# A change to a kernel

A Trainium2 kernel in raw Bass. Each change is traced through the code before it is run; then its result is given, and at the end why.

## The inputs

From the reference program:

~~~python
D_MODEL = 1024
BATCH = 1
SEQ = 256
DEPTH = 2
GRID_W = 64
CTX_LEN = 256
N_MIXERS = 2
N_HEADS = 16
HEAD_DIM = D_MODEL // N_HEADS
NA_KH = 8
NA_KW = 16
NA_QCB = NA_KW
NA_KCB = 2 * NA_KW
WA_KV_HEADS = 4
WA_GROUPS = N_HEADS // WA_KV_HEADS
WA_WINDOW = 128
WA_BLOCK = 128
D_FF = 2816
FFN_RES = 0.5
ROPE_BASE = 10000.0
N_MOD = 9
ALPHA = (2 * DEPTH) ** 0.25
BETA = (8 * DEPTH) ** -0.25
LN_EPS = 1e-5
NEG_INF = -1e30
N_NA_LAYERS = (DEPTH + 1) // 2
N_WA_LAYERS = DEPTH // 2
EPS = 1e-6
FFN_DIM = 1408
Q_BLOCK = 128
SB_HEADS = 4
SB_HEAD_DIM = 64
SB_WIDTH = SB_HEADS * SB_HEAD_DIM
ML_HEADS = 4
ML_HEAD_DIM = 128
ML_WIDTH = ML_HEADS * ML_HEAD_DIM
ML_CHUNK = 128
ML_CONV = 4
ML_FORGET_BIAS_LO = 3.0
ML_FORGET_BIAS_HI = 6.0
MLA_HEADS = 4
MLA_NOPE = 64
MLA_ROPE = 32
MLA_QK = MLA_NOPE + MLA_ROPE
MLA_V = 64
MLA_WIDTH = MLA_HEADS * MLA_V
MLA_Q_RANK = 256
MLA_KV_RANK = 128
ROPE_THETA = 10000.0
N_BRANCH = 3
N_IN = sum(w for _, w in SEGMENTS)
_drawn_inputs = setup_inputs
def setup_inputs(seed=0):
    out = dict(first_inputs(seed))
    for name, value in second_inputs(seed + 1).items():
        if name != "x":
            out[name + "_2"] = value
    return out
def setup_inputs(seed=0):
    import zlib
    import numpy as np
    out = dict(_drawn_inputs(seed))
    spreads = {}
    factors = {'b_mod': 4.81,
     'na_rpb': 8.0,
     'wa_sinks': 8.0,
     'ffn1_norm_2': 4.368,
     'mix_norm_2': 3.165,
     'ml_conv_b_2': 50.69,
     'ml_out_norm_2': 7.252,
     'mla_q_norm_2': 8.0,
     'mla_kv_norm_2': 8.0,
     'mla_q_gain_2': 8.0,
     'mla_k_gain_2': 8.0,
     'ffn2_norm_2': 5.486}
    for name, (base, spread) in spreads.items():
        noise = np.random.default_rng([zlib.crc32(name.encode()), seed]).standard_normal(out[name].shape)
        drawn = base * np.exp(spread * noise) if base else spread * noise
        out[name] = __import__('jax').numpy.asarray(drawn.astype(out[name].dtype))
    for name, factor in factors.items():
        out[name] = (out[name] * factor).astype(out[name].dtype)
    return out
~~~

## The kernel

This version passes the check below. Parts that the changes do not touch are left out, as marked.

~~~python
from contextlib import ExitStack
import numpy as np
import concourse.bass as bass
from concourse import mybir
P = 128
D = 1024
KC = D // P
S = 256
T2 = 2 * S
FF = 2816
HALF = FF // 2
FC = HALF // P
FF2 = 1408
NH = 16
HD = 64
GRID_W = 64
# ... lines 17 to 22 left out
START_CHUNKS = 2 * KC
# ... lines 24 to 26 left out
QK = 96
# ... lines 28 to 37 left out
        self.sem, self.name, self.book, self.n = sem, name, book, 0
    def up(self, label=None):
        self.n += 1
        if label is not None:
            self.book[(self.name, label)] = self.n
        return self.sem, 1
    def here(self):
        return self.sem, self.n
    def at(self, *label):
        label = label[0] if len(label) == 1 else label
        if (self.name, label) not in self.book:
            self.book.setdefault("missing", set()).add((self.name, label))
        return self.sem, self.book.get((self.name, label), 1)
def columns(*widths):
    at, out = 0, {}
# ... lines 53 to 58 left out
CONSTW, N_CONSTW = columns(("rope_cos", S), ("rope_sin", S))
# ... lines 60 to 63 left out
VEC2, N_VEC2 = columns(("ffn1_norm", KC), ("mix_norm", KC), ("ffn2_norm", KC), ("b_sbq", 2), ("b_sbk", 2),
                       ("b_mlqk", 8), ("b_mlo", 4), ("b_cq", 2), ("b_ckv", 1), ("b_kr", 1), ("b_gates", 24),
                       ("conv_w", 32), ("conv_b", 8), ("ml_gain", 4), ("q_norm", 2), ("kv_norm", 1),
                       ("q_gain", 1), ("k_gain", 1))
# ... lines 68 to 73 left out
        at, n = cols[name]
# ... lines 75 to 128 left out
    phases = {}
    def ffn(name, arrays, at, halves):
        for half in range(halves):
# ... lines 132 to 152 left out
    for ph in phases.values():
        ph.u0 = u
        u += ph.n
    return phases
def build(nc, A, book):
    phases = plan()
# ... lines 159 to 161 left out
    def sb(name, shape, dt=F32, scope=ctx, ahead=0):
        if ahead:
            scope.enter_context(nc.sbuf_tensor("ahead_of_" + name, [P, ahead // 4], F32))
        return scope.enter_context(nc.sbuf_tensor(name, shape, dt))
    def sem(name):
        return ctx.enter_context(nc.semaphore(name))
    def tally(name):
        return Tally(sem(name), name, book)
    banks = ctx.enter_context(nc.psum_tensor("banks", [P, 8, 512], F32))
    raw = [sb(f"raw{i}", [P, FC * 256]) for i in range(2)]
    whi = [sb(f"whi{i}", [P, FC * 256], F32R) for i in range(2)]
    wlo = [sb(f"wlo{i}", [P, FC * 256], F32R) for i in range(2)]
    h = sb("h", [P, KC, T2])
    squares = sb("squares", [P, 2, T2])
    sums = sb("sums", [P, 2, T2])
    scaled = sb("scaled", [P, 2, T2])
    full_u = sb("full_u", [P, 2, T2])
    rstd = sb("rstd", [P, T2])
    var = sums[:, 0]
    k1 = sb("k1", [P, N_CONST1])
    small = sb("small", [P, 160])
    v2 = sb("v2", [P, 2, N_VEC2])
    vX1 = sb("vX1", [P, KC])
    vX0 = sb("vX0", [P, KC])
# ... lines 186 to 192 left out
    vS1 = sb("vS1", [P, 7, KC, 2], scope=block1)
    vS0 = sb("vS0", [P, 7, KC, 2], scope=block1)
# ... lines 195 to 197 left out
    uhi = sb("uhi", [P, KC, T2], F32R, scope=block1)
    ulo = sb("ulo", [P, KC, T2], F32R, scope=block1)
# ... lines 200 to 257 left out
    def c(name):
        table, cols = next((t, n) for t, n in ((k1, CONST1), (window_tables, CONSTW), (k2, CONST2)) if name in n)
        at, n = cols[name]
        return table[:, at:at + n]
    def vec2(l, name, k=0, n=1):
        at = VEC2[name][0] + k
# ... lines 264 to 268 left out
    product = sem("product_done")
    evicted = sem("product_evicted")
# ... lines 271 to 286 left out
    f_silu, f_hi, f_split = sem("ffn_silu_done"), sem("ffn_hidden_hi_done"), sem("ffn_hidden_split_done")
    PE_, ACT_, DVE_, POOL_ = tally("pe_step"), tally("act_step"), tally("dve_step"), tally("pool_step")
    f_scaled, f_full = sem("ffn_gate_scaled"), sem("ffn_hidden_done")
    vec2_loaded = sem("block2_vectors_loaded")
    N_INPUTS, N_BLOCK2 = 2, 3
    def plus(x, k, it):
        return x if it is None else x + k * it
# ... lines 294 to 299 left out
    after_norm = [ph for name, ph in phases.items() if name.endswith((".in0", ".q", ".z"))]
    split_early = {ph.u0 + 1 for ph in after_norm}
    def split_hi(act, u, it=None, early=False):
        if u >= n_units or (it is None and u in split_early and not early):
            return
        act.wait_ge(landed[u % 2], plus(16 * (u // 2 + 1), 16, it))
        if u >= 2:
            act.wait_ge(product, plus(2 * (u - 1), 4, it))
        act.copy(whi[u % 2][:, 0:unit_size[u]], raw[u % 2][:, 0:unit_size[u]]).then_inc(hi_done, 1)
    def split_lo(dve, u, it=None, early=False):
        if u >= n_units or (it is None and u in split_early and not early):
            return
        n = unit_size[u]
        dve.wait_ge(hi_done, plus(u + 1, 2, it))
        dve.tensor_tensor(wlo[u % 2][:, 0:n], raw[u % 2][:, 0:n], whi[u % 2][:, 0:n].bitcast(F32),
                          ALU.subtract).then_inc(lo_done, 1)
# ... lines 316 to 318 left out
    def split_hi_piece(act, u, piece):
        a = split_piece(u, piece)
        if piece == 0:
            act.wait_ge(landed[u % 2], 16 * (u // 2 + 1))
            act.wait_ge(product, 2 * (u - 1))
        ins = act.copy(whi[u % 2][:, a], raw[u % 2][:, a])
        if piece:
            ins.then_inc(hi_done, 1)
        else:
            ins.then_inc(*ACT_.up(("first half hi", u)))
    def split_lo_piece(dve, u, piece):
        a = split_piece(u, piece)
        if piece:
            dve.wait_ge(hi_done, u + 1)
        else:
            dve.wait_ge(*ACT_.at("first half hi", u))
        ins = dve.tensor_tensor(wlo[u % 2][:, a], raw[u % 2][:, a], whi[u % 2][:, a].bitcast(F32), ALU.subtract)
        if piece:
            ins.then_inc(lo_done, 1)
        else:
            ins.then_inc(*DVE_.up(("first half lo", u)))
    def split_lo_half(dve, u, piece):
        a = split_piece(u, piece)
        dve.wait_ge(hi_done, u + 1)
        ins = dve.tensor_tensor(wlo[u % 2][:, a], raw[u % 2][:, a], whi[u % 2][:, a].bitcast(F32), ALU.subtract)
        if piece:
# ... lines 345 to 352 stand in the diff
        if pairs:
            with e.Fori(0, pairs) as it:
                for j in range(2):
                    one(ph.u0 + first + j, 2 * it + (first + j), it)
        for i in range(first + 2 * pairs, ph.n):
            one(ph.u0 + i, i, None)
    def start_unit(pe, u, it=None, per=2):
        pe.wait_ge(lo_done, plus(u + 1, per, it))
        if u >= 2:
            pe.wait_ge(evicted, plus(u - 1, per, it))
    def bank(u, half):
        return 2 * (u % 2) + half
    def cols(t, u, k, a, b):
        return t[u % 2][:, k * 256 + a:k * 256 + b]
    def feature_major(pe, u, half, chunks, x_hi, x_lo, T, out=None, arrived=None):
        out = banks[:, bank(u, half), 0:T] if out is None else out
        for n, k in enumerate(chunks):
            if arrived is not None:
                pe.wait_ge(*arrived(k))
            w_hi, w_lo = cols(whi, u, k, half * P, half * P + P), cols(wlo, u, k, half * P, half * P + P)
            pe.matmul(out, w_hi, x_hi[:, k, 0:T], start=(n == 0), stop=False)
            pe.matmul(out, w_hi, x_lo[:, k, 0:T], start=False, stop=False)
            mm = pe.matmul(out, w_lo, x_hi[:, k, 0:T], start=False, stop=(n == len(chunks) - 1))
        return mm
    def chunk_product(pe, u, half, k, x_hi, x_lo, T):
        out = banks[:, bank(u, half), 0:T]
        w_hi, w_lo = cols(whi, u, k, half * P, half * P + P), cols(wlo, u, k, half * P, half * P + P)
# ... lines 380 to 386 left out
        w_hi, w_lo = cols(whi, u, k, half * P, half * P + P), cols(wlo, u, k, half * P, half * P + P)
# ... lines 388 to 400 left out
        for cc in range(4, KC):
# ... lines 402 to 407 left out
        for bank_, summed, last, ready, name in (
                (4 + 2 * part, sums[:, 0, a:b], h[:, KC - 1, a:b], h_ready(s, KC - 1, part), "mean"),
                (5 + 2 * part, sums[:, 1, a:b], squares[:, (KC - 1) % 2, a:b], ACT_.at("sq", s, KC - 1, part), "means")):
# ... lines 411 to 428 left out
    def first_two_units_pe(pe, ph, s):
        u0, u1 = ph.u0, ph.u0 + 1
        first_latents_pe(pe, u0, s)
        start_unit(pe, u1)
        for half in range(2):
            part_unit(pe, u1, half, KC, uhi, ulo, 0)
        for k in range(KC):
            pe.wait_ge(*DVE_.at("u", s, k, 1))
            for half in range(2):
                mm = part_product(pe, u0, half, k, uhi, ulo, 1, k == 0, k == KC - 1)
                if k == KC - 1:
# ... lines 440 to 447 stand in the diff
            for v in (u,):
                for half in range(2):
                    out = banks[:, bank(v, half), 0:T]
                    w_hi, w_lo = (cols(t, v, k, half * P, half * P + P) for t in (whi, wlo))
                    pe.matmul(out, w_hi, x_hi[:, k, 0:T], start=(k == 0), stop=False)
                    pe.matmul(out, w_hi, x_lo[:, k, 0:T], start=False, stop=False)
                    mm = pe.matmul(out, w_lo, x_hi[:, k, 0:T], start=False, stop=(k == KC - 1))
                    if k == KC - 1:
                        mm.then_inc(product, 1)
            if s == 7 and k >= SQUARES_BEHIND:
                square_mean_pe(pe, k - SQUARES_BEHIND)
        if s == 7:
            for k in range(KC - SQUARES_BEHIND, KC):
                square_mean_pe(pe, k)
# ... lines 462 to 472 left out
    MOD_FIRST = {"L0.ffn0.in0": 16, "L0.ffn0.out0": 32, "L0.ffn0.in1": 44, "L0.q": 60, "L0.k": 64, "L0.ffn1.in0": 72,
# ... lines 474 to 476 left out
    def mod_load(pool, n, it=None):
# ... lines 478 to 481 left out
        first = MOD_FIRST[name]
# ... lines 483 to 490 left out
    def mod_products(dve, n, it=None, source=None, ready=None):
        source_of_start = source is not None
        source = mod_slot[:, n % 2] if source is None else source
        ready = (mod_landed[n % 2], plus(16 * ((n - START_CHUNKS) // 2 + 1), 32, it)) if ready is None else ready
# ... lines 495 to 569 left out
        at = VEC1["b_mod"][0] + n
# ... lines 571 to 604 left out
        first, last = chunks[0] * KC, (chunks[-1] + 1) * KC
        mv = mods[:].rearrange("p l m v -> p (l m) v")[:, first:last]
        at = VEC1["b_mod"][0]
        bias = v1[:, at + first:at + last].rearrange("p (m o) -> p m o", o=1)
# ... lines 609 to 649 left out
        for cc in range(KC):
# ... lines 651 to 657 left out
    def squares_act(act, s, T, source, ccs):
        for cc in ccs:
            act.wait_ge(*source(cc))
# ... lines 661 to 676 stand in the diff
            else:
# ... lines 678 to 700 stand in the diff
        else:
# ... lines 702 to 719 stand in the diff
            if ready is not None:
                act.wait_ge(*ready(cc))
            x = h[:, cc] if src is None else src(cc)
            chunk_input_act(act, s, T, cc, scale, shift, x_hi, x)
    def chunk_input_act(act, s, T, cc, scale, shift, x_hi, x):
# ... lines 725 to 732 left out
        act.activation(full_u[:, cc % 2, 0:S], x[:, 0:S], ACT.Identity, scale=scale(cc, 0),
                       bias=shift(cc, 0)).then_inc(*ACT_.up(("full", s, cc)))
    def full_ctx_pool(pool, s):
        for cc in range(KC):
# ... lines 737 to 745 left out
    def low_dve(dve, s, T, cc, x_hi, x_lo):
        dve.wait_ge(*ACT_.at("full", s, cc))
        if T == T2:
            dve.wait_ge(*POOL_.at("full", s, cc))
        dve.tensor_tensor(x_lo[:, cc, 0:T], full_u[:, cc % 2, 0:T], x_hi[:, cc, 0:T].bitcast(F32),
                          ALU.subtract).then_inc(*DVE_.up(("u", s, cc)))
    def normed(cc):
        return (scaled, full_u)[cc // 2 % 2][:, cc % 2]
    def low2_dve(dve, s, l, name, cc, x_hi, x_lo):
        dve.wait_ge(*ACT_.at("u hi", s, cc))
        dve.scalar_tensor_tensor(x_lo[:, cc, 0:S], normed(cc)[:, 0:S], vec2(l, name, cc),
                                 x_hi[:, cc, 0:S].bitcast(F32), ALU.mult, ALU.subtract)\
            .then_inc(*DVE_.up(("u", s, cc)))
    def residual_pool(pool, s, T):
        if s < 5:
# ... lines 761 to 767 stand in the diff
            else:
                pool.tensor_scalar(h[:, cc, 0:T], h[:, cc, 0:T], gA[:, s - 1, cc:cc + 1],
                                   bA[:, s - 1, cc:cc + 1], ALU.mult, ALU.add).then_inc(*POOL_.up(("h", s, cc)))
    def last_evicted(ph):
        return lambda cc: (DVE_.at("half of last unit", ph.u0) if cc == KC - 2 else (evicted, ph.u0 + cc // 2 + 1))
# ... lines 773 to 779 left out
    def add_part_dve(dve, s, cc, part, gated_by, ready):
        a, b = PARTS[part]
        u, half = out_of(s).u0 + cc // 2, cc % 2
# ... lines 783 to 787 left out
        ins = dve.scalar_tensor_tensor(h[:, cc, a:b], banks[:, bank(u, half), a:b], gated_by(cc, part),
# ... lines 789 to 799 left out
        dve.tensor_scalar(var[:, a:b], var[:, a:b], 0.0, None, ALU.max).then_inc(*DVE_.up(("var", s, part)))
# ... lines 801 to 817 left out
        u0 = out_of(s).u0
        split_lo(dve, u0 + 3)
        for cc in range(4, KC):
# ... lines 821 to 823 left out
        for cc in range(4):
# ... lines 825 to 829 left out
        for cc in range(2):
# ... lines 831 to 855 left out
        for cc in range(5, KC):
# ... lines 857 to 874 left out
        for cc in ccs:
# ... lines 876 to 929 left out
        u0 = out_of(s).u0
# ... lines 931 to 938 left out
        for cc in (4, 5, 6):
# ... lines 940 to 944 left out
        for cc in range(2):
# ... lines 946 to 950 left out
        for cc in range(3, KC):
# ... lines 952 to 963 left out
        for cc in ccs:
# ... lines 965 to 967 left out
        before = None if cc <= 4 else part
        pool.wait_ge(*h_ready(s, cc, part))
        if cc == 0:
            pool.tensor_copy(sums[:, 0, a:b], h[:, 0, a:b]).then_inc(*POOL_.up(("sum", s, cc, part)))
# ... lines 972 to 989 left out
    def norm_in_parts_pool(pool, s):
        for cc in range(4):
            part_sums_pool(pool, s, cc, None)
        for cc in (4, 5, 6):
            part_sums_pool(pool, s, cc, 0)
        part_sums_pool(pool, s, 4, 1)
        for cc in range(KC):
# ... lines 997 to 1001 left out
        for cc in range(KC):
            part_full_pool(pool, s, cc, 1)
        T = T2 if s < 4 else S
        for cc in range(KC):
            for part in range(T // S):
                pool.wait_ge(*ACT_.at("u hi", s, cc, part))
                pool.wait_ge(*POOL_.at("full", s, cc, part))
            pool.tensor_scalar(h[:, cc, 0:T], h[:, cc, 0:T], gA[:, s - 1, cc:cc + 1],
                               bA[:, s - 1, cc:cc + 1], ALU.mult, ALU.add).then_inc(*POOL_.up(("h", s, cc)))
    def scale1(s):
# ... lines 1012 to 1040 stand in the diff
        act.activation(u2hi[:, cc, 0:S], h[:, cc, 0:S], ACT.Identity, scale=vec2(l, name, cc))\
            .then_inc(*ACT_.up(("u hi", s, cc)))
    def folded_lo_dve(dve, s, cc):
        l, name = FOLDED[s]
        dve.wait_ge(*ACT_.at("u hi", s, cc))
        dve.scalar_tensor_tensor(u2lo[:, cc, 0:S], h[:, cc, 0:S], vec2(l, name, cc),
                                 u2hi[:, cc, 0:S].bitcast(F32), ALU.mult, ALU.subtract)\
            .then_inc(*DVE_.up(("u", s, cc)))
# ... lines 1049 to 1057 left out
    def first_z_units_pe(pe, l, s):
        u0 = phases[f"M{l}.z"].u0
        for u, x_hi, x_lo, ready in ((u0, yhi, ylo, "first"), (u0 + 1, u2hi, u2lo, "u")):
            start_unit(pe, u)
            for k in range(KC):
                pe.wait_ge(*DVE_.at(ready, s, k))
                for half in range(2):
                    mm = chunk_product(pe, u, half, k, x_hi, x_lo, S)
# ... lines 1066 to 1072 stand in the diff
            dve.wait_ge(product, 2 * u0 + half + 1)
# ... lines 1074 to 1115 stand in the diff
            if cc == 5:
                first_z_dve(dve, l)
            if cc < KC:
                if cc >= 4:
# ... lines 1120 to 1125 left out
    def norm2_act(act, s, l, name, x_hi):
        rstd_act(act, s, S, False)
        for cc in range(KC):
            act.wait_ge(*DVE_.at("n", s, cc))
            act.activation(x_hi[:, cc, 0:S], normed(cc)[:, 0:S], ACT.Identity, scale=vec2(l, name, cc))\
                .then_inc(*ACT_.up(("u hi", s, cc)))
            if cc in (4, 5):
                split_hi_piece(act, TAKES[s].u0 + 2, cc - 4)
    seen, at = {}, 0
    for name, ph in phases.items():
        if ".in" in name:
            seen[name] = at
# ... lines 1138 to 1202 stand in the diff
            f = seen[name] + u - ph.u0
            if T == T2 or u == ph.u0:
                split_hi(act, u + 1, it)
            act.wait_ge(product, plus(2 * u + 1, 4, it))
            if u >= 2:
                act.wait_ge(evicted, plus(u - 1, 2, it))
            act.activation(buf["a"][:, u % 2, 0:T], banks[:, bank(u, 0), 0:T], ACT.Silu).then_inc(f_silu, 1)
            if T == S and (it is not None or u + 1 < ph.u0 + ph.n):
                split_hi(act, u + 2, it)
            act.wait_ge(evicted, plus(u + 1, 2, it))
            act.copy(buf["hi"][:, i, 0:T], buf["full"][:, u % 2, 0:T]).then_inc(f_hi, 1)
        sweep(act, ph, one, 2 if T == S else 0)
    def ffn_in_dve(dve, name, T, buf):
        ph = phases[name]
        def one(u, i, it):
# ... lines 1218 to 1224 left out
            dve.tensor_tensor(buf["full"][:, u % 2, 0:T], buf["a"][:, u % 2, 0:T], banks[:, bank(u, 1), 0:T],
                              ALU.mult).then_inc(evicted, 1)
# ... lines 1227 to 1229 left out
            dve.tensor_tensor(buf["lo"][:, i, 0:T], buf["full"][:, u % 2, 0:T],
                              buf["hi"][:, i, 0:T].bitcast(F32), ALU.subtract).then_inc(f_split, 1)
# ... lines 1232 to 1236 left out
    def ffn_out_pe(pe, name, T, buf, s=None):
        ph, before = phases[name], seen[name.replace("out", "in")]
# ... lines 1239 to 1246 left out
    def out_pe(pe, name, T, x_hi, x_lo, arrived, s=None):
        ph = phases[name]
# ... lines 1249 to 1261 left out
    def out_act(act, name, s=None, T=None):
        ph = phases[name]
        if name not in ("M0.wo", "M1.wo"):
            split_hi(act, ph.u0 + 1)
        for i in range(ph.n):
# ... lines 1267 to 1283 left out
                    split_hi(act, TAKES[s].u0 + 1, early=True)
                continue
            if i < ph.n - 1:
                squares_act(act, s, T, last_evicted(ph), (2 * i, 2 * i + 1))
# ... lines 1288 to 1297 stand in the diff
        for i in range(2 if s in (1, 2, 3, 4) else ph.n):
            u = ph.u0 + i
            if i or name not in ("M0.wo", "M1.wo"):
                split_lo(dve, u + 1)
# ... lines 1302 to 1307 stand in the diff
                if ready is not None:
                    dve.wait_ge(*ready(cc))
                for kind, a, b in kinds(T):
                    ins = dve.scalar_tensor_tensor(h[:, cc, a:b], banks[:, bank(u, half), a:b], gated_by(cc, kind),
                                                   h[:, cc, a:b], ALU.mult, ALU.add)
                if half == 0 and i == ph.n - 1:
                    ins.then_inc(*DVE_.up(("half of last unit", ph.u0)))
# ... lines 1315 to 1335 left out
    def gate1(s):
        return lambda cc, kind: vG[:, s, cc, kind:kind + 1]
    def block1_ffn(engine, e, tag, s, T):
        after = dict(s=s + 1, T=T)
        if engine == "pe":
# ... lines 1341 to 1361 stand in the diff
                    mod_loads(e, f"{tag}.{part}")
            if T == T2:
                if s == 3:
# ... lines 1365 to 1398 left out
                    p0, a = tile["at"]
# ... lines 1400 to 1493 left out
        return dict(tiles=tiles, n=n, **more)
# ... lines 1495 to 1506 left out
                    tiles[-1]["added ready"] = POOL_.at("bias", hd, t) if t < 2 else None
# ... lines 1508 to 1527 left out
        for what, T in (("q", Tq), ("k", T2)):
# ... lines 1529 to 1547 left out
        ph = phases[f"{tag}.v"]
# ... lines 1549 to 1576 left out
        for what, T, dst, scale in (("q", Tq, qT, -HD ** -0.5), ("k", T2, kT, 1.0)):
# ... lines 1578 to 1593 left out
        ph = phases[f"{tag}.v"]
# ... lines 1595 to 1630 left out
        ph = phases[f"{tag}.v"]
# ... lines 1632 to 1671 left out
                    pool.tensor_tensor(bias, mask, bias, ALU.subtract).then_inc(*POOL_.up(("bias", 2 * ck + side, t)))
# ... lines 1673 to 1684 left out
    LF, CUM, FTOT, R_, M_, RMAX, NEGM, EXPARG, EXPS, DEN, RDEN, SS, MNEW, ABS = 0, 1, 2, 3, 4, 5, 6, 7, 9, 11, 13, 14, 15, 16
# ... lines 1686 to 2600 left out
    def _(pe):
# ... lines 2602 to 2607 left out
        block1_ffn("pe", pe, "L0.ffn1", 2, T2)
        block1_ffn("pe", pe, "L1.ffn0", 3, T2)
        qkv_pe(pe, "L1", 4, S)
# ... lines 2611 to 2617 stand in the diff
            ffn_in_pe(pe, f"M{l}.ffn0.in0", s, S, u2hi, u2lo)
            ffn_out_pe(pe, f"M{l}.ffn0.out0", S, NARROW)
            mix_pe(pe, l, s + 1)
# ... lines 2621 to 2625 left out
    def _(act):
# ... lines 2627 to 2631 left out
        norm_in_parts_act(act, 2)
        block1_ffn("act", act, "L0.ffn1", 2, T2)
        block1_ffn("act", act, "L1.ffn0", 3, T2)
# ... lines 2635 to 2641 stand in the diff
            act.dma_start(dst[:], A[src]).then_inc(block2_loaded, 16)
        for l in range(2):
            s = 7 + 3 * l
# ... lines 2645 to 2655 left out
    def _(dve):
# ... lines 2657 to 2659 left out
        attention_dve(dve, "L0", na_steps(), uhi, ulo)
        out_dve(dve, "L0.wo", T2, gate1(1), lambda cc: POOL_.at("h", 1, cc), 2)
        block1_ffn("dve", dve, "L0.ffn1", 2, T2)
# ... lines 2663 to 2670 stand in the diff
            s = 7 + 3 * l
            half_gate = lambda cc, kind: 0.5
            folded_in_dve(dve, f"M{l}.ffn0.in0", s, NARROW)
# ... lines 2674 to 2797 left out
~~~

## The check

Each version is built for the chip and then run in the instruction-level simulator with its race detector on. The run must end, and the outputs must be finite and agree with the reference within bounds. A version can fail by a data race, a semaphore race, a deadlock, NaN or inf, wrong values, a read of memory that it has not written, or a refusal by the build. The simulator fills memory that was never written with NaN and refuses most reads of bytes that still belong to an earlier tile. The race detector takes semaphore waits and drains, with what follows from them, as order. Queue order serves between TensorE's matmuls and transposes, except in the row-tile case below; on another engine it does not order a compute instruction's write after an earlier compute instruction's read, whatever the distance. It also counts as data races, when nothing orders them, two engines on one PSUM bank and 32-partition quadrant, reads included; two matmuls from different row tiles of one tiling mode into one bank and quadrant; and two Pool instructions in which different Q7 cores both read or both write the same 16 partitions, the cores being counted from each operand's start partition. A wait on an engine's compute instruction covers its earlier compute instructions. Most reads of SBUF or PSUM bytes last written under another tensor's name are refused, padding included.

## Change 1, to the kernel above

~~~diff
--- before.py
+++ after.py
@@ -345,8 +345,8 @@
             ins.then_inc(lo_done, 1)
         else:
             ins.then_inc(*DVE_.up(("first half lo", u)))
-    def sweep(e, ph, one, tail=0):
-        first = min(2, ph.n)
+    def sweep(e, ph, one, tail=0, first=2):
+        first = min(first, ph.n)
         for i in range(first):
             one(ph.u0 + i, i, None)
         pairs = (ph.n - first - 1 - tail) // 2 if ph.n >= 8 else 0
@@ -440,8 +440,24 @@
                     mm.then_inc(product, 1)
         for half in range(2):
             part_unit(pe, u1, half, KC, uhi, ulo, 1).then_inc(product, 1)
-    def first_unit(pe, ph, s, x_hi, x_lo, T):
+    CENTRED_UNITS = 3
+    def centred_first_unit(pe, ph, s):
         u = ph.u0
+        mean_pe(pe, s, S, last_evicted(BEFORE_CENTRED[s]))
+        start_unit(pe, u)
+        for k in range(KC):
+            pe.wait_ge(*DVE_.at("centred input", s, k))
+            for half in range(2):
+                out = banks[:, bank(u, half), 0:S + 2]
+                w_hi, w_lo = (cols(t, u, k, half * P, half * P + P) for t in (whi, wlo))
+                pe.matmul(out, w_hi, uhi[:, k, 0:S + 2], start=(k == 0), stop=False)
+                pe.matmul(out, w_hi, ulo[:, k, 0:S + 2], start=False, stop=False)
+                mm = pe.matmul(out, w_lo, uhi[:, k, 0:S + 2], start=False, stop=(k == KC - 1))
+                if k == KC - 1:
+                    mm.then_inc(product, 1)
+            if k == 1:
+                means_pe(pe, s, S)
+    def first_unit(pe, ph, s, x_hi, x_lo, T, u):
         start_unit(pe, u)
         for k in range(KC):
             pe.wait_ge(*DVE_.at("u", s, k))
@@ -661,16 +677,21 @@
             if cc >= 2:
                 act.wait_ge(*(PE_.at("sq mean", cc - 2) if s == 7 else POOL_.at("sq sum", s, cc - 2)))
             act.activation(squares[:, cc % 2, 0:T], h[:, cc, 0:T], ACT.Square).then_inc(*ACT_.up(("sq", s, cc)))
+    def sum_pool(pool, s, T, source, cc):
+        pool.wait_ge(*source(cc))
+        if cc == 0:
+            pool.tensor_copy(sums[:, 0, 0:T], h[:, 0, 0:T]).then_inc(*POOL_.up(("sum", s, cc)))
+        else:
+            pool.wait_ge(*POOL_.at("sum", s, cc - 1))
+            pool.tensor_tensor(sums[:, 0, 0:T], sums[:, 0, 0:T], h[:, cc, 0:T], ALU.add)\
+                .then_inc(*POOL_.up(("sum", s, cc)))
     def sums_pool(pool, s, T, source, mean):
         for cc in range(KC - 1):
-            if mean:
-                pool.wait_ge(*source(cc))
-                if cc == 0:
-                    pool.tensor_copy(sums[:, 0, 0:T], h[:, 0, 0:T]).then_inc(*POOL_.up(("sum", s, cc)))
-                else:
-                    pool.wait_ge(*POOL_.at("sum", s, cc - 1))
-                    pool.tensor_tensor(sums[:, 0, 0:T], sums[:, 0, 0:T], h[:, cc, 0:T], ALU.add)\
-                        .then_inc(*POOL_.up(("sum", s, cc)))
+            if mean and cc % 2 == 0 and cc < KC - 2:
+                sum_pool(pool, s, T, source, cc)
+                sum_pool(pool, s, T, source, cc + 1)
+            if mean and cc == KC - 3:
+                sum_pool(pool, s, T, source, KC - 2)
             pool.wait_ge(*ACT_.at("sq", s, cc))
             if cc == 0:
                 pool.tensor_copy(sums[:, 1, 0:T], squares[:, 0, 0:T]).then_inc(*POOL_.up(("sq sum", s, cc)))
@@ -678,23 +699,74 @@
                 pool.wait_ge(*POOL_.at("sq sum", s, cc - 1))
                 pool.tensor_tensor(sums[:, 1, 0:T], sums[:, 1, 0:T], squares[:, cc % 2, 0:T], ALU.add)\
                     .then_inc(*POOL_.up(("sq sum", s, cc)))
-    def means_pe(pe, s, T, source):
-        def mean_of(bank_, summed, x, ready):
-            pe.matmul(banks[:, bank_, 0:T], c("mean1024"), summed, start=True, stop=False)
-            pe.wait_ge(*ready)
-            return pe.matmul(banks[:, bank_, 0:T], c("mean1024"), x, start=False, stop=True)
-        if source is not None:
-            pe.wait_ge(*POOL_.at("sum", s, KC - 2))
-            mean_of(4, sums[:, 0, 0:T], h[:, KC - 1, 0:T], source(KC - 1)).then_inc(*PE_.up(("mean", s)))
+    def mean_of(pe, bank_, summed, x, ready, T):
+        pe.matmul(banks[:, bank_, 0:T], c("mean1024"), summed, start=True, stop=False)
+        pe.wait_ge(*ready)
+        return pe.matmul(banks[:, bank_, 0:T], c("mean1024"), x, start=False, stop=True)
+    def mean_pe(pe, s, T, source):
+        pe.wait_ge(*POOL_.at("sum", s, KC - 2))
+        mean_of(pe, 4, sums[:, 0, 0:T], h[:, KC - 1, 0:T], source(KC - 1), T).then_inc(*PE_.up(("mean", s)))
+    def means_pe(pe, s, T):
         pe.wait_ge(*POOL_.at("sq sum", s, KC - 2))
-        mean_of(5, sums[:, 1, 0:T], squares[:, (KC - 1) % 2, 0:T], ACT_.at("sq", s, KC - 1))\
+        mean_of(pe, 5, sums[:, 1, 0:T], squares[:, (KC - 1) % 2, 0:T], ACT_.at("sq", s, KC - 1), T)\
             .then_inc(*PE_.up(("means", s)))
     TAKES = {s: ph for s, ph in zip([x for x in range(6)] + list(range(7, 13)), after_norm)}
     CENTRED = {5: TAKES[5], 6: TAKES[7]}
+    BEFORE_CENTRED = {5: phases["L1.wo"], 6: phases["L1.ffn1.out1"]}
+    CENTRED_IN = {"L1.ffn1.in0": 5, "M0.ffn0.in0": 6}
+    centred_mean = sums[:, 1, S:T2]
+    def rstd_of(s, T):
+        return rstd[:, S:T2] if s == 6 else rstd[:, 0:T]
+    def centred_vectors(s):
+        return (vS1[:, s, :, 0], vS0[:, s, :, 0]) if s == 5 else (vX1[:], vX0[:])
+    def early_result(j, half):
+        return (scaled, full_u)[half][:, j % 2, (j // 2) * S:(j // 2 + 1) * S]
+    def early_shift(j):
+        return small[:, 2 * j:2 * j + 2]
+    def centred_columns_dve(dve, s):
+        if s == 6:
+            l, name = FOLDED[s + 1]
+            at = VEC2[name][0]
+            gain = v2[:, l, at:at + KC]
+            dve.wait_ge(vec2_loaded, 16)
+            dve.tensor_tensor(vX1[:], vS1[:, s, :, 0], gain, ALU.mult).then_inc(*DVE_.up())
+            dve.tensor_tensor(vX0[:], vS0[:, s, :, 0], gain, ALU.mult).then_inc(*DVE_.up())
+            dve.wait_ge(*DVE_.here())
+        shift = centred_vectors(s)[1]
+        for i in range(2):
+            dve.tensor_copy(uhi[:, :, S + i], shift).then_inc(*DVE_.up())
+        dve.wait_ge(*DVE_.here())
+        for i in range(2):
+            dve.tensor_tensor(ulo[:, :, S + i], shift, uhi[:, :, S + i].bitcast(F32), ALU.subtract)\
+                .then_inc(*DVE_.up(("centred columns", s)))
+    def centred_hi_act(act, s, cc):
+        act.wait_ge(*DVE_.at("centred", s, cc))
+        act.activation(uhi[:, cc, 0:S], h[:, cc, 0:S], ACT.Identity, scale=centred_vectors(s)[0][:, cc:cc + 1])\
+            .then_inc(*ACT_.up(("centred hi", s, cc)))
+    def centred_lo_dve(dve, s, cc):
+        dve.wait_ge(*ACT_.at("centred hi", s, cc))
+        dve.scalar_tensor_tensor(ulo[:, cc, 0:S], h[:, cc, 0:S], centred_vectors(s)[0][:, cc:cc + 1],
+                                 uhi[:, cc, 0:S].bitcast(F32), ALU.mult, ALU.subtract)\
+            .then_inc(*DVE_.up(("centred input", s, cc)))
+    def early_evict_dve(dve, s, j):
+        u = CENTRED[s].u0 + j
+        b = bank(u, 0)
+        dve.wait_ge(product, 2 * u + 2)
+        dve.tensor_copy(early_shift(j), banks[:, b:b + 2, S]).then_inc(*DVE_.up())
+        for half in range(2):
+            ins = dve.tensor_tensor(early_result(j, half), banks[:, b + half, 0:S], rstd_of(s, S), ALU.mult)
+            if half:
+                ins.then_inc(evicted, 1)
+            else:
+                ins.then_inc(*DVE_.up(("early result", s, j)))
     def rstd_act(act, s, T, mean):
         if mean:
             act.wait_ge(*PE_.at("mean", s))
+            act.copy(centred_mean, banks[:, 4, 0:T]).then_inc(*ACT_.up(("mean copy", s)))
             act.activation(var[:, 0:T], banks[:, 4, 0:T], ACT.Square).then_inc(*ACT_.up(("mean2", s)))
+            act.wait_ge(*DVE_.at("centred columns", s))
+            for cc in range(KC):
+                centred_hi_act(act, s, cc)
             split_hi_piece(act, CENTRED[s].u0 + 1, 1)
             act.wait_ge(*DVE_.at("var", s))
             act.activation(var[:, 0:T], var[:, 0:T], ACT.Ln, bias=c("ln_eps")).then_inc(*ACT_.up())
@@ -702,18 +774,26 @@
             act.wait_ge(*PE_.at("means", s))
             act.activation(var[:, 0:T], banks[:, 5, 0:T], ACT.Ln, bias=c("rms_eps")).then_inc(*ACT_.up())
         act.wait_ge(*ACT_.here())
-        act.activation(rstd[:, 0:T], var[:, 0:T], ACT.Exp, scale=-0.5).then_inc(*ACT_.up(("rstd", s)))
-    CENTRED_EARLY = 4
+        act.activation(rstd_of(s, T), var[:, 0:T], ACT.Exp, scale=-0.5).then_inc(*ACT_.up(("rstd", s)))
+    CENTRED_AHEAD = 2
     def centre_dve(dve, s, T):
+        u = CENTRED[s].u0 + 1
+        split_lo_piece(dve, u, 0)
+        dve.wait_ge(*ACT_.at("mean copy", s))
+        for cc in range(CENTRED_AHEAD):
+            centre_chunk(dve, s, T, cc)
+        for cc in range(KC):
+            centred_lo_dve(dve, s, cc)
+            if cc + CENTRED_AHEAD < KC:
+                centre_chunk(dve, s, T, cc + CENTRED_AHEAD)
         dve.wait_ge(*ACT_.at("mean2", s))
         dve.wait_ge(*PE_.at("means", s))
         dve.tensor_tensor(var[:, 0:T], banks[:, 5, 0:T], var[:, 0:T], ALU.subtract).then_inc(*DVE_.up())
         dve.wait_ge(*DVE_.here())
         dve.tensor_scalar(var[:, 0:T], var[:, 0:T], 0.0, None, ALU.max).then_inc(*DVE_.up(("var", s)))
-        for cc in range(CENTRED_EARLY):
-            centre_chunk(dve, s, T, cc)
+        split_lo_piece(dve, u, 1)
     def centre_chunk(dve, s, T, cc):
-        dve.tensor_tensor(h[:, cc, 0:T], h[:, cc, 0:T], banks[:, 4, 0:T], ALU.subtract)\
+        dve.tensor_tensor(h[:, cc, 0:T], h[:, cc, 0:T], centred_mean, ALU.subtract)\
             .then_inc(*DVE_.up(("centred", s, cc)))
     def layer_input_act(act, s, T, ready, scale, shift, x_hi, src=None):
         for cc in range(KC):
@@ -761,7 +841,13 @@
             full_ctx_pool(pool, s)
             pool.wait_ge(*POOL_.at("full", s, KC - 1))
         for cc in range(KC):
-            pool.wait_ge(*ACT_.at("full", s, cc))
+            if s == 5:
+                pool.wait_ge(*ACT_.at("rstd", s))
+                pool.wait_ge(*DVE_.at("centred input", s, cc))
+                pool.tensor_tensor(h[:, cc, 0:T], h[:, cc, 0:T], rstd_of(s, T), ALU.mult).then_inc(*POOL_.up())
+                pool.wait_ge(*POOL_.here())
+            else:
+                pool.wait_ge(*ACT_.at("full", s, cc))
             if s == 0:
                 pool.tensor_scalar(h[:, cc, 0:T], h[:, cc, 0:T], ALPHA, None, ALU.mult)\
                     .then_inc(*POOL_.up(("h", s, cc)))
@@ -1012,29 +1098,6 @@
         return lambda cc, kind: vS1[:, s, cc, kind:kind + 1]
     def shift1(s):
         return lambda cc, kind: vS0[:, s, cc, kind:kind + 1]
-    def norm1_dve(dve, s, T):
-        split_lo_piece(dve, CENTRED[s].u0 + 1, 0)
-        centre_dve(dve, s, T)
-        dve.wait_ge(*ACT_.at("rstd", s))
-        for cc in range(KC + 1):
-            if cc < KC:
-                dve.wait_ge(*DVE_.at("centred", s, cc))
-                dve.tensor_tensor(h[:, cc, 0:T], h[:, cc, 0:T], rstd[:, 0:T], ALU.mult)\
-                    .then_inc(*DVE_.up(("n", s, cc)))
-            if cc < KC - CENTRED_EARLY:
-                centre_chunk(dve, s, T, cc + CENTRED_EARLY)
-            if cc and s < 6:
-                low_dve(dve, s, T, cc - 1, uhi, ulo)
-        split_lo_piece(dve, CENTRED[s].u0 + 1, 1)
-    def norm1_act(act, s, T):
-        rstd_act(act, s, T, True)
-        if s < 6:
-            layer_input_act(act, s, T, lambda cc: DVE_.at("n", s, cc), scale1(s), shift1(s), uhi)
-            return
-        for cc in range(KC):
-            act.wait_ge(*DVE_.at("n", s, cc))
-            act.activation(h[:, cc, 0:T], h[:, cc, 0:T], ACT.Identity, scale=vS1[:, s, cc, 0:1],
-                           bias=vS0[:, s, cc, 0:1]).then_inc(*ACT_.up(("h", s, cc)))
     FOLDED = {7: (0, "ffn1_norm"), 9: (0, "ffn2_norm"), 10: (1, "ffn1_norm"), 12: (1, "ffn2_norm")}
     def folded_hi_act(act, s, cc):
         l, name = FOLDED[s]
@@ -1066,7 +1129,7 @@
                     if k == KC - 1:
                         mm.then_inc(product, 1)
                 if ready == "first" and k == 3:
-                    means_pe(pe, s, S, None)
+                    means_pe(pe, s, S)
     def first_z_dve(dve, l):
         u0 = phases[f"M{l}.z"].u0
         for half in range(2):
@@ -1074,42 +1137,45 @@
             dve.tensor_tensor(sbq[:, half], banks[:, bank(u0, half), 0:S], rstd[:, 0:S], ALU.mult)\
                 .then_inc(*DVE_.up(("sbq scaled", l, half)))
     def last_norm1_dve(dve, s):
-        l, name = FOLDED[s + 1]
-        at = VEC2[name][0]
-        gain = v2[:, l, at:at + KC]
-        dve.wait_ge(vec2_loaded, 16)
-        dve.tensor_tensor(vX1[:], vS1[:, s, :, 0], gain, ALU.mult).then_inc(*DVE_.up())
-        dve.tensor_tensor(vX0[:], vS0[:, s, :, 0], gain, ALU.mult).then_inc(*DVE_.up(("vX", s)))
-        split_lo_piece(dve, CENTRED[s].u0 + 1, 0)
+        u0 = CENTRED[s].u0
+        def scale_chunk(cc):
+            dve.wait_ge(*DVE_.at("centred", s, cc))
+            dve.tensor_tensor(h[:, cc, 0:S], h[:, cc, 0:S], rstd_of(s, S), ALU.mult)\
+                .then_inc(*DVE_.up(("n", s, cc)))
         centre_dve(dve, s, S)
         dve.wait_ge(*ACT_.at("rstd", s))
-        for cc in range(KC + 1):
-            if cc < KC:
-                dve.wait_ge(*DVE_.at("centred", s, cc))
-                dve.tensor_tensor(h[:, cc, 0:S], h[:, cc, 0:S], rstd[:, 0:S], ALU.mult)\
-                    .then_inc(*DVE_.up(("n", s, cc)))
-            if cc < KC - CENTRED_EARLY:
-                centre_chunk(dve, s, S, cc + CENTRED_EARLY)
-            if cc:
-                k = cc - 1
-                dve.wait_ge(*ACT_.at("u hi", s + 1, k))
-                dve.tensor_scalar(h[:, k, 0:S], h[:, k, 0:S], vS1[:, s, k, 0:1], vS0[:, s, k, 0:1],
-                                  ALU.mult, ALU.add).then_inc(*DVE_.up(("h", s, k)))
-                dve.wait_ge(*DVE_.at("h", s, k))
-                folded_lo_dve(dve, s + 1, k)
-        split_lo_piece(dve, CENTRED[s].u0 + 1, 1)
+        early_evict_dve(dve, s, 0)
+        scale_chunk(0)
+        scale_chunk(1)
+        split_lo(dve, u0 + 2)
+        for cc in range(KC):
+            if cc == 3:
+                early_evict_dve(dve, s, 1)
+                split_lo(dve, u0 + 3)
+            if cc + 2 < KC:
+                scale_chunk(cc + 2)
+            dve.wait_ge(*ACT_.at("h", s, cc))
+            folded_lo_dve(dve, s + 1, cc)
+        early_evict_dve(dve, s, 2)
+        split_lo(dve, u0 + 4)
     SQUARES_BEHIND = 2
     def last_norm1_act(act, s):
+        u0 = CENTRED[s].u0
         rstd_act(act, s, S, True)
-        act.wait_ge(*DVE_.at("vX", s))
+        split_hi(act, u0 + 2)
         for cc in range(KC):
             act.wait_ge(*DVE_.at("n", s, cc))
             act.activation(u2hi[:, cc, 0:S], h[:, cc, 0:S], ACT.Identity, scale=vX1[:, cc:cc + 1],
                            bias=vX0[:, cc:cc + 1]).then_inc(*ACT_.up(("u hi", s + 1, cc)))
+            act.wait_ge(*ACT_.here())
+            act.activation(h[:, cc, 0:S], h[:, cc, 0:S], ACT.Identity, scale=vS1[:, s, cc, 0:1],
+                           bias=vS0[:, s, cc, 0:1]).then_inc(*ACT_.up(("h", s, cc)))
+            if cc == 2:
+                split_hi(act, u0 + 3)
             if cc >= SQUARES_BEHIND:
-                squares_act(act, s + 1, S, lambda k: DVE_.at("h", s, k), (cc - SQUARES_BEHIND,))
-        squares_act(act, s + 1, S, lambda k: DVE_.at("h", s, k), range(KC - SQUARES_BEHIND, KC))
-        split_hi(act, TAKES[s + 1].u0 + 2)
+                squares_act(act, s + 1, S, lambda k: ACT_.at("h", s, k), (cc - SQUARES_BEHIND,))
+        split_hi(act, u0 + 4)
+        squares_act(act, s + 1, S, lambda k: ACT_.at("h", s, k), range(KC - SQUARES_BEHIND, KC))
     def norm2_dve(dve, s, l, name, x_hi, x_lo):
         dve.wait_ge(*ACT_.at("rstd", s))
         for cc in range(KC + 1):
@@ -1138,65 +1204,106 @@
             at += ph.n
     WIDE = dict(hi=fhi, lo=flo, a=silu_a, full=hidden)
     NARROW = dict(hi=f2hi, lo=f2lo, a=silu_a2, full=hidden2)
+    f_shift = sem("ffn_shift_copied")
+    SHIFTED = ("L1.ffn1.in0", "L1.ffn1.in1")
     folded_seen, at = {}, 0
-    for name in ("M0.ffn0.in0", "M0.ffn1.in0", "M1.ffn0.in0", "M1.ffn1.in0"):
+    for name in (*SHIFTED, "M0.ffn0.in0", "M0.ffn1.in0", "M1.ffn0.in0", "M1.ffn1.in0"):
         folded_seen[name] = at
         at += phases[name].n
     def folded_in_act(act, name, s, buf):
         ph = phases[name]
         def one(u, i, it):
             f, g = seen[name] + u - ph.u0, folded_seen[name] + u - ph.u0
+            early = s == 7 and it is None and u < ph.u0 + CENTRED_UNITS
             if u == ph.u0 and s != 7:
                 split_hi(act, u + 2)
             act.wait_ge(f_scaled, plus(g + 1, 2, it))
-            act.activation(buf["a"][:, u % 2, 0:S], buf["a"][:, u % 2, 0:S], ACT.Silu).then_inc(f_silu, 1)
-            if it is not None or ph.u0 < u < ph.u0 + ph.n - 1:
+            if name in SHIFTED:
+                act.wait_ge(f_shift, plus(g + 1, 2, it))
+            shift = dict(bias=small[:, 2 * (u % 2):2 * (u % 2) + 1]) if name in SHIFTED else {}
+            act.activation(buf["a"][:, u % 2, 0:S], buf["a"][:, u % 2, 0:S], ACT.Silu, **shift).then_inc(f_silu, 1)
+            if not early and (it is not None or ph.u0 < u < ph.u0 + ph.n - 1):
                 split_hi(act, u + 2, it)
             act.wait_ge(f_full, plus(g + 1, 2, it))
             act.copy(buf["hi"][:, i, 0:S], buf["full"][:, u % 2, 0:S]).then_inc(f_hi, 1)
-        sweep(act, ph, one, 2)
+        sweep(act, ph, one, 2, CENTRED_UNITS if s == 7 else 2)
     def folded_in_dve(dve, name, s, buf):
         ph = phases[name]
         def one(u, i, it):
             f, g = seen[name] + u - ph.u0, folded_seen[name] + u - ph.u0
             if u == ph.u0:
-                if s == 7:
-                    split_lo(dve, u + 2)
                 dve.wait_ge(*ACT_.at("rstd", s))
+            if s == 7 and it is None and u < ph.u0 + CENTRED_UNITS:
+                j = u - ph.u0
+                if f >= 2:
+                    dve.wait_ge(f_split, f - 1)
+                dve.wait_ge(*DVE_.at("early result", s - 1, j))
+                dve.wait_ge(evicted, u + 1)
+                dve.scalar_tensor_tensor(buf["a"][:, u % 2, 0:S], early_result(j, 0), early_shift(j)[:, 0:1],
+                                         rstd[:, 0:S], ALU.add, ALU.mult).then_inc(f_scaled, 1)
+                dve.scalar_tensor_tensor(buf["full"][:, u % 2, 0:S], early_result(j, 1), early_shift(j)[:, 1:2],
+                                         rstd[:, 0:S], ALU.add, ALU.mult).then_inc(*DVE_.up(("early up", s, j)))
+                dve.wait_ge(*DVE_.at("early up", s, j))
+                dve.wait_ge(f_silu, f + 1)
+                dve.tensor_tensor(buf["full"][:, u % 2, 0:S], buf["a"][:, u % 2, 0:S], buf["full"][:, u % 2, 0:S],
+                                  ALU.mult).then_inc(f_full, 1)
+                dve.wait_ge(f_hi, f + 1)
+                dve.tensor_tensor(buf["lo"][:, i, 0:S], buf["full"][:, u % 2, 0:S],
+                                  buf["hi"][:, i, 0:S].bitcast(F32), ALU.subtract).then_inc(f_split, 1)
+                return
             dve.wait_ge(product, plus(2 * u + 1, 4, it))
             if f >= 2:
                 dve.wait_ge(f_split, plus(f - 1, 2, it))
             dve.tensor_tensor(buf["a"][:, u % 2, 0:S], banks[:, bank(u, 0), 0:S], rstd[:, 0:S], ALU.mult)                .then_inc(f_scaled, 1)
             dve.wait_ge(product, plus(2 * u + 2, 4, it))
+            if name in SHIFTED:
+                b = bank(u, 0)
+                dve.tensor_copy(small[:, 2 * (u % 2):2 * (u % 2) + 2], banks[:, b:b + 2, S]).then_inc(f_shift, 1)
             dve.tensor_tensor(buf["full"][:, u % 2, 0:S], banks[:, bank(u, 1), 0:S], rstd[:, 0:S], ALU.mult)                .then_inc(evicted, 1)
             if u == ph.u0 and s != 7:
                 split_lo(dve, u + 2)
             dve.wait_ge(evicted, plus(u + 1, 2, it))
             dve.wait_ge(f_silu, plus(f + 1, 2, it))
-            dve.tensor_tensor(buf["full"][:, u % 2, 0:S], buf["a"][:, u % 2, 0:S], buf["full"][:, u % 2, 0:S],
-                              ALU.mult).then_inc(f_full, 1)
+            if name in SHIFTED:
+                dve.wait_ge(f_shift, plus(g + 1, 2, it))
+                dve.scalar_tensor_tensor(buf["full"][:, u % 2, 0:S], buf["full"][:, u % 2, 0:S],
+                                         small[:, 2 * (u % 2) + 1:2 * (u % 2) + 2], buf["a"][:, u % 2, 0:S],
+                                         ALU.add, ALU.mult).then_inc(f_full, 1)
+            else:
+                dve.tensor_tensor(buf["full"][:, u % 2, 0:S], buf["a"][:, u % 2, 0:S], buf["full"][:, u % 2, 0:S],
+                                  ALU.mult).then_inc(f_full, 1)
             if it is not None or ph.u0 < u < ph.u0 + ph.n - 1:
                 split_lo(dve, u + 2, it)
             dve.wait_ge(f_hi, plus(f + 1, 2, it))
             dve.tensor_tensor(buf["lo"][:, i, 0:S], buf["full"][:, u % 2, 0:S],
                               buf["hi"][:, i, 0:S].bitcast(F32), ALU.subtract).then_inc(f_split, 1)
-        sweep(dve, ph, one, 2)
+        sweep(dve, ph, one, 2, CENTRED_UNITS if s == 7 else 2)
     def ffn_in_pe(pe, name, s, T, x_hi, x_lo):
         ph = phases[name]
+        centred = CENTRED_IN.get(name)
         def one(u, i, it):
             if T == T2 and ph in after_norm and u <= ph.u0 + 1:
                 if u == ph.u0 and s:
                     first_two_units_pe(pe, ph, s)
                 return
-            if ph in after_norm and u == ph.u0:
-                first_unit(pe, ph, s, x_hi, x_lo, T)
-                if s in FOLDED and s != 7:
-                    means_pe(pe, s, S, None)
+            if centred is not None and u == ph.u0 and it is None:
+                centred_first_unit(pe, ph, centred)
+                return
+            if centred == 6 and it is None and u == ph.u0 + CENTRED_UNITS:
+                first_unit(pe, ph, s, x_hi, x_lo, T, u)
+                return
+            if centred is None and ph in after_norm and u == ph.u0:
+                first_unit(pe, ph, s, x_hi, x_lo, T, u)
+                means_pe(pe, s, S)
                 return
             start_unit(pe, u, it)
+            early = centred == 6 and it is None and u < ph.u0 + CENTRED_UNITS
             for half in range(2):
-                feature_major(pe, u, half, range(KC), x_hi, x_lo, T).then_inc(product, 1)
-        sweep(pe, ph, one)
+                if early or name.startswith("L1.ffn1"):
+                    feature_major(pe, u, half, range(KC), uhi, ulo, S + 2).then_inc(product, 1)
+                else:
+                    feature_major(pe, u, half, range(KC), x_hi, x_lo, T).then_inc(product, 1)
+        sweep(pe, ph, one, 0, CENTRED_UNITS + 1 if centred == 6 else 2)
     def ffn_in_act(act, name, T, buf):
         ph = phases[name]
         def one(u, i, it):
@@ -1288,10 +1395,7 @@
                 continue
             act.preload_act_table_set("natural_log_exp_and_others")
             squares_act(act, s, T, last_evicted(ph), (KC - 2,))
-            if s in CENTRED:
-                split_hi_piece(act, CENTRED[s].u0 + 1, 0)
-            else:
-                split_hi(act, TAKES[s].u0 + 1, early=True)
+            split_hi_piece(act, CENTRED[s].u0 + 1, 0)
             squares_act(act, s, T, last_evicted(ph), (KC - 1,))
     def out_dve(dve, name, T, gated_by, ready, s=None):
         ph = phases[name]
@@ -1302,6 +1406,8 @@
             if (s in FOLDED or s in FIRST_FOLDED) and i:
                 for cc in (2 * i - 2, 2 * i - 1):
                     folded_lo_dve(dve, s, cc) if s in FOLDED else first_lo_dve(dve, s, cc)
+            if s in CENTRED and i == 1:
+                centred_columns_dve(dve, s)
             for half in range(2):
                 cc = 2 * i + half
                 dve.wait_ge(product, 2 * u + half + 1)
@@ -1341,21 +1447,25 @@
             for half in range(2):
                 ffn_in_pe(e, f"{tag}.in{half}", s, T, uhi, ulo)
                 ffn_out_pe(e, f"{tag}.out{half}", T, WIDE, s + 1 if half and T == T2 else None)
-            if T == S:
-                means_pe(e, s + 1, T, last_evicted(phases[f"{tag}.out1"]))
         if engine == "act":
             for half in range(2):
-                ffn_in_act(e, f"{tag}.in{half}", T, WIDE)
+                if T == S:
+                    folded_in_act(e, f"{tag}.in{half}", s, WIDE)
+                else:
+                    ffn_in_act(e, f"{tag}.in{half}", T, WIDE)
                 if half and T == T2:
                     norm_in_parts_act(e, s + 1)
                 else:
                     out_act(e, f"{tag}.out{half}", **(after if half else {}))
         if engine == "dve":
             for half in range(2):
-                ffn_in_dve(e, f"{tag}.in{half}", T, WIDE)
+                if T == S:
+                    folded_in_dve(e, f"{tag}.in{half}", s, WIDE)
+                else:
+                    ffn_in_dve(e, f"{tag}.in{half}", T, WIDE)
                 out_dve(e, f"{tag}.out{half}", T, gate1(s),
                         last_evicted(phases[f"{tag}.out0"]) if half else lambda cc: POOL_.at("h", s, cc),
-                        s + 1 if half and T == T2 else None)
+                        s + 1 if half else None)
         if engine == "pool":
             for part in ("in0", "out0", "in1"):
                 if f"{tag}.{part}" in MOD_FIRST:
@@ -2611,7 +2721,6 @@
         qkv_done(pe, "L1")
         attention_pe(pe, "L1", wa_steps())
         out_pe(pe, "L1.wo", S, uhi, ulo, lambda k: DVE_.at("L1", "out", k))
-        means_pe(pe, 5, S, last_evicted(phases["L1.wo"]))
         block1_ffn("pe", pe, "L1.ffn1", 5, S)
         for l in range(2):
             s = 7 + 3 * l
@@ -2635,7 +2744,7 @@
         qkv_act(act, "L1", S)
         attention_act(act, "L1", wa_steps(), uhi, 1)
         out_act(act, "L1.wo", 5, S)
-        norm1_act(act, 5, S)
+        rstd_act(act, 5, S, True)
         block1_ffn("act", act, "L1.ffn1", 5, S)
         last_norm1_act(act, 6)
         for dst, src in ((k2, "const2"), (rows2, "rows2"), (positions, "positions")):
@@ -2663,8 +2772,8 @@
         block1_ffn("dve", dve, "L1.ffn0", 3, T2)
         qkv_dve(dve, "L1")
         attention_dve(dve, "L1", wa_steps(), uhi, ulo)
-        out_dve(dve, "L1.wo", S, gate1(4), lambda cc: POOL_.at("h", 4, cc))
-        norm1_dve(dve, 5, S)
+        out_dve(dve, "L1.wo", S, gate1(4), lambda cc: POOL_.at("h", 4, cc), 5)
+        centre_dve(dve, 5, S)
         block1_ffn("dve", dve, "L1.ffn1", 5, S)
         last_norm1_dve(dve, 6)
         for l in range(2):
~~~

### Trace

1. The diff, hunk by hunk.
   - `sweep` gains `first`, which sets how many units run before the Fori.
   - `centred_first_unit` is new. It uses PE banks 0 and 1, columns 0:S+2, with `uhi`/`ulo`. `first_unit` now takes `u`.
   - `sum_pool` and `sums_pool` reorder Pool's sums.
   - `mean_pe` and `means_pe` are split, on banks 4 and 5.
   - New helpers: `centred_mean` (sums[:,1,256:512]), `rstd_of`, `early_result` (scaled, full_u), `early_shift` (small), `centred_columns_dve`, the centred hi and lo, and `early_evict_dve`.
   - `rstd_act`, `centre_dve` and `residual_pool` are rewritten, and norm1_* is removed.
   - `last_norm1_*` is rewritten.
   - `folded_in_act` and `folded_in_dve` gain a shift (`f_shift`, `small`) and an early path. L1.ffn1.in0 and in1 now go through them in place of `ffn_in_act` and `ffn_in_dve`.
   - `ffn_in_pe`, `out_act`, `out_dve`, `block1_ffn` and the engine bodies are adapted.

2. `sums_pool`: does every chunk still get summed? cc=0 gives sums 0,1; cc=2 gives 2,3; cc=4 gives 4,5; cc=5 gives 6. All of 0..6 are made, in order. Sum 6 waits on DVE's "half of last unit", which depends only on `product`, so Pool cannot block ACT's squares in a circle.

3. Centring: `centre_chunk` writes `h` after "mean copy". ACT's copy follows its wait on PE "mean" and its own squares, and PE "mean" follows Pool's sum 6. So the readers of `h` (Pool's sums, PE, ACT Square) are finished. `uhi[:, cc, 0:S]` is overwritten by ACT after that same PE wait, which covers every matmul of L1.wo.

4. `centred_columns_dve` writes columns S and S+1 at i==1 of the out phase. L1.wo reads `x_hi` only to S, and the earlier wide readers precede a product wait that DVE has already passed. The label is booked at the last increment, so ACT's wait covers both columns and vX1, vX0.

5. PE's `means_pe` after k==1 waits on Pool's sq sum 6 and ACT's sq 7. ACT finishes its squares before `rstd_act`, so the centred inputs and means form no cycle.

6. `small` slots: unit u+2 overwrites the slot of u. ACT's read is covered by DVE's wait on `f_silu`. DVE's own read carries `f_full`, which ACT waits on before `f_hi`, and DVE waits on `f_hi`. Same-engine write after read is therefore ordered by a wait, as needed.

7. Counters: `folded_seen` starts L1.ffn1.in0 at 0 and in1 at 11 (FC=11), M0.ffn0.in0 at 22. `f_scaled`, `f_full` and `f_shift` rise by one a unit; `f_shift` ends at 22. These agree.

8. Weight splits in L1.ffn1. Are all units still split once? In the passing version, `ffn_in_act` had
   `if T == T2 or u == ph.u0: split_hi(act, u + 1, it)` and then, for T==S, `split_hi(act, u + 2, it)`.
   For in0, u0+1 lies in `split_early`, so that first call returned at once and pieces did the work. For in1, `split_early` has no entry: `after_norm` takes only names ending in ".in0", ".q", ".z". So the first call really split unit u0+1 of in1.

9. New code for in1, with U its first unit: `folded_in_act` does `if u == ph.u0 and s != 7: split_hi(act, u + 2)`, that is U+2. Its other call, under `it is not None or ph.u0 < u < ph.u0 + ph.n - 1`, gives U+3 and up. Nothing splits U+1. `folded_in_dve` is alike: `split_lo(dve, u + 2)` at U, then U+3 onward.

10. Could out0 split U+1 instead? Some lines of `out_act` are left out, but that part is unchanged. In the passing code in1 made its own split of U+1 at T==S and T==T2 alike, so a second one in out0 would put `hi_done` one too high. DVE's printed line in `out_dve`, `split_lo(dve, u + 1)`, ends at U on the last out0 unit. On entry to in1, then, `hi_done` is U+1 and `lo_done` is U+1.

11. Run in1 by hand. PE computes unit U (`lo_done` ≥ U+1) and raises `product` to 2U+2. ACT's `split_hi(U+2)` waits `product` ≥ 2(U+1), met, and raises `hi_done` to U+2. DVE scales, copies the shift, raises `evicted`, then enters `split_lo(U+2)`, which waits `hi_done` ≥ U+3. ACT performs Silu. At U its later split is skipped (`ph.u0 < u` is false), and it waits `f_full` ≥ g+1. DVE raises `f_full` only after the split it is stuck in. PE waits `lo_done` ≥ U+2 for unit U+1, which only DVE could raise. All three stand still.

12. For in0 the same call is right: U+1 was split by pieces, so `split_hi(u0+2)` takes `hi_done` to u0+3. The M phases use only .in0, with U+1 split early in `out_act`. Only L1.ffn1.in1 lacks it.

13. The s==7 path: ACT splits u0+2, u0+3, u0+4 in `last_norm1_act`. The sweep with first=3 and n=11 has (11-3-1-2)//2 = 2 pairs, units 3..6, splitting 5..8; the tail splits 9..11. PE uses first=4 with 3 pairs, 4..9, then 10. These match.

14. Block 2's SBUF placement against `uhi`, still read by M0's first units, is in lines left out and is not judged.

15. Forecast: the missing split of in1's second unit blocks ACT, DVE and PE on every schedule, before the last norm is reached. No race was found ahead of it in the printed lines. The run should hang.

Verdict before the run: it deadlocks (chance of passing: 5 in 100).

### Result

The version deadlocked.

~~~text
DeadlockException: Deadlock detected!
simulate(): machine quiescent with 8 timeline(s) still parked — deadlock:
  Core 0: DVE waits for ACT, ACT waits for DVE.
  The program has branches, so an instruction said to be still to come may never run.
  Core 0: DVE is stuck at I-21673 (TensorTensor, kernel.py:314): weights_hi_done (Sem102) is 133 and must be >= 134. ACT I-16937 (TensorCopy, kernel.py:308) would add 1, but comes 4 instructions after I-16931, where ACT is stuck; 119 more instructions would add to it.
  Core 0: ACT is stuck at I-16931 (TensorCopy, kernel.py:1228): ffn_hidden_done (Sem147) is 11 and must be >= 12. DVE I-21677 (TensorScalarPtr, kernel.py:1269) would add 1, but comes 2 instructions after I-21673, where DVE is stuck; 36 more instructions would add to it.
  Core 0: PE is stuck at I-8316 (EventSemaphore, just before kernel.py:373): weights_lo_done (Sem103) is 132 and must be >= 133. DVE I-21673 (TensorTensor, kernel.py:314) would add 1, but DVE is stuck at it; 120 more instructions would add to it.
  Core 0: PL is stuck at I-24671 (TensorCopy, kernel.py:683): product_evicted (Sem105) is 132 and must be >= 143. ACT I-17332 (Activation, kernel.py:2450) would add 1, but comes 210 instructions after I-16931, where ACT is stuck; 121 more instructions would add to it.
  Core 0: SP is stuck at I-24921 (FusedRegOps, just before kernel.py:297): weights_lo_done (Sem103) is 132 and must be >= 133. DVE I-21673 (TensorTensor, ker
~~~

## Trying a fix

Steps 8 to 11 found this fault. With U = 131, DVE needs `weights_hi_done` 134 but has 133, ACT needs `ffn_hidden_done` 12 but has 11, and PE needs `weights_lo_done` 133 but has 132. Unit 132 of `L1.ffn1.in1` needs both its splits.

~~~diff
--- before.py
+++ after.py
@@ -1217,4 +1217,5 @@
             early = s == 7 and it is None and u < ph.u0 + CENTRED_UNITS
             if u == ph.u0 and s != 7:
+                split_hi(act, u + 1)
                 split_hi(act, u + 2)
             act.wait_ge(f_scaled, plus(g + 1, 2, it))
@@ -1262,4 +1263,5 @@
             dve.tensor_tensor(buf["full"][:, u % 2, 0:S], banks[:, bank(u, 1), 0:S], rstd[:, 0:S], ALU.mult)                .then_inc(evicted, 1)
             if u == ph.u0 and s != 7:
+                split_lo(dve, u + 1)
                 split_lo(dve, u + 2)
             dve.wait_ge(evicted, plus(u + 1, 2, it))
~~~

At U, ACT now takes `hi_done` to U+3 and DVE takes `lo_done` to U+3, so PE can start U+1. The `.in0` phases stay as they were, because `split_early` makes both new calls return there or, at s == 7, they are not made. The remaining risk is the code after the hang, never yet run: the three early units of M0 and the placement of `u2hi` against `uhi`, which rests on left-out lines. The printed counts agree, so a pass is somewhat more likely than not. Chance of passing: 66 in 100.

The patched version passed the check.

The pass confirms that the missing splits of `L1.ffn1.in1`'s second unit were the fault, and that the M0 early units and the block 2 placement hold under the check; the patched version was not run on a chip. The patch cures the fault. It keeps both U+2 splits ahead of Silu on ACT and of the `f_full` product on DVE, as change 1 placed them. Neither hunk was tested alone.

## Why change 1 failed

The rule comes from the code: `split_lo` for u needs `hi_done` at u+1, one increment per unit split, so each unit must be split once and in order. Before the change, `if T == T2 or u == ph.u0: split_hi(act, u + 1, it)` gave `L1.ffn1.in1` its second unit. A chip would hang too (not run): the Trainium skill's page on debugging hangs names unsatisfiable semaphore waits as a cause.

The trace in hindsight. The forecast before the run was right, and by the real cause. Steps 8 to 11 decided it.

Step 2 is false in "which depends only on `product`": before that increment DVE in `out_dve` also waits on `ready(cc)` and, through `split_lo(dve, u + 1)`, on `hi_done`.

Step 12 is false for `M0.ffn0.in0` in "with U+1 split early in `out_act`": only the first half is split there. The second half, which raises `hi_done`, is split by `split_hi_piece(act, CENTRED[s].u0 + 1, 1)` in `rstd_act`. The step's conclusion stands.

Step 10 rested partly on left-out lines of `out_act`; the message settles it, since a `lo_done` of 132 is U+1, and a `hi_done` of 133 is one more after the split of U+2. The block 2 placement that step 14 left unjudged is not shown by the failing run, but the patched version passed the check.

To carry over. When a phase is moved to a shared routine that assumes an early split of its second unit, list which unit every split call covers in that phase and check that each `hi_done` wait can be met in unit order.
